# A change to a kernel

A Trainium2 kernel in raw Bass. Each change is traced through the code before it is run; then its result is given, and at the end why.

## The inputs

From the reference program:

~~~python
D_MODEL = 1024
BATCH = 1
SEQ = 1024
DEPTH = 1
GLA_HEADS = 4
GLA_KEY_DIM = D_MODEL // 2
GLA_VALUE_DIM = D_MODEL
GLA_HEAD_K = GLA_KEY_DIM // GLA_HEADS
GLA_HEAD_V = GLA_VALUE_DIM // GLA_HEADS
GATE_RANK = 16
GATE_NORMALIZER = 16.0
CHUNK = 64
POOL_GROUPS = 4
POOL_WIDTH = D_MODEL // 2
POOL_GROUP_W = POOL_WIDTH // POOL_GROUPS
POOL_OUT_GROUP_W = D_MODEL // POOL_GROUPS
POOL_WINDOWS = (2, 4, 8, 16)
N_BRANCHES = 2
D_FF = -(-8 * D_MODEL // (3 * 256)) * 256
IN_WIDTH = 2 * GLA_KEY_DIM + 2 * GLA_VALUE_DIM + 2 * GATE_RANK + POOL_WIDTH + N_BRANCHES * D_MODEL
EPS = 1e-6
ML_HEADS = 4
ML_QK = 64
ML_V = 128
ML_CONV = 4
ML_CHUNK = 64
MLA_HEADS = 8
MLA_NOPE = 64
MLA_ROPE = 32
MLA_V = 64
MLA_Q_RANK = 256
MLA_KV_RANK = 128
ROPE_THETA = 10000.0
Q_BLOCK = 128
D_FF_2 = 4 * D_MODEL
ML_WIDTH = ML_HEADS * ML_V
MLA_WIDTH = MLA_HEADS * MLA_V
MIX_WIDTH = ML_WIDTH + MLA_WIDTH
QK_COLS = 2 * ML_HEADS * ML_QK
GATE_COLS = 2 * ML_HEADS
_drawn_inputs = setup_inputs
def setup_inputs(seed=0):
    out = dict(first_inputs(seed))
    for name, value in second_inputs(seed + 1).items():
        if name != "x":
            out[name + "_2"] = value
    return out
def setup_inputs(seed=0):
    import zlib
    import numpy as np
    out = dict(_drawn_inputs(seed))
    spreads = {}
    factors = {'b_decay_fwd': 3.6,
     'b_decay_bwd': 3.493,
     'conv_b_2': 23.009,
     'q_norm_2': 6.955,
     'kv_norm_2': 4.3,
     'ml_head_norm_2': 8.0}
    for name, (base, spread) in spreads.items():
        noise = np.random.default_rng([zlib.crc32(name.encode()), seed]).standard_normal(out[name].shape)
        drawn = base * np.exp(spread * noise) if base else spread * noise
        out[name] = jnp.asarray(drawn.astype(out[name].dtype))
    for name, factor in factors.items():
        out[name] = (out[name] * factor).astype(out[name].dtype)
    return out
~~~

## The kernel

This version passes the check below. Parts that the changes do not touch are left out, as marked.

~~~python
import itertools
from contextlib import ExitStack
import concourse.bass as bass
from concourse import mybir
ALU = mybir.AluOpType
ACT = mybir.ActivationFunctionType
AX = mybir.AxisListType
F32 = mybir.dt.float32
F32R = mybir.dt.float32r
I32 = mybir.dt.int32
BF16 = mybir.dt.bfloat16
P = 128
# ... lines 13 to 15 left out
HALF = 512
EPS = 1e-6
GH = 4
C = T // P
D_FF = 2816
D_FF2 = 4096
BIG = 3.0e38
# ... lines 23 to 36 left out
U_WO = U_YA + KT
U_IN2 = U_WO + KT
N_IN2 = 17
U_QKV = U_IN2 + N_IN2
U_WO2 = U_QKV + 16
U_END = U_WO2 + 2 + 2 * (KT - 2)
NORMS = [("mix", 8), ("ffn", 8), ("final", 8), ("mix2", 0), ("post_mix", 8),
         ("post_mix_b", 6), ("mlp", 0), ("post_mlp", 8)]
NORM_AT = {}
SQ_BASE = {}
_b = 0
for _i, (_name, _n) in enumerate(NORMS):
    NORM_AT[_name] = _i
    SQ_BASE[_name] = _b
    _b += _n
THREE = {U_IN2 + 4} | {U_QKV + 2 * h for h in range(8)}
LANDED = []
_c = [0, 0]
for _u in range(U_END):
    _c[_u % 2] += 48 if _u in THREE else 16
    LANDED.append(_c[_u % 2])
ORDER = (0, 1, 2, 3, 4, 5, 6)
FIRST = (0, 4, 6, 1, 3, 2, 5)
PARTED = (6, 1, 2, 3, 5)
BANK = (0, 1, 2, 3, 0, 2, 3)
RING = 4
HALF1 = (4, 4, 3)
PAIRS1 = [(c, t) for c in range(3) for t in range(HALF1[c])]
# ... lines 65 to 114 left out
class Step:
    def __init__(self, c, s=0, i=0):
        self.c, self.s, self.i = c, s, i
    def __add__(self, k):
        return Step(self.c + k, self.s, self.i)
    def times(self, m, plus=0):
        v = self.c * m + plus
        return self.i * (self.s * m) + v if self.s else v
    @property
    def par(self):
        return self.c % 2
    def nth(self, plus=0):
        v = self.c // 2 + 1 + plus
        return self.i * (self.s // 2) + v if self.s else v
    def landed(self):
        return self.i * (8 * self.s) + LANDED[self.c] if self.s else LANDED[self.c]
SEMS = ("p_norm pt_out w_hi w_split unit_done sq_done sq_added norm_sum norm_mean rstd_ready hi_ready lo_ready "
# ... lines 132 to 135 left out
        "o_lo wpool_loaded u_loaded yb_ready gates_sig merged_hi pool_consts pool_step "
        "pooled_ready merged_lo yb_scaled merged_ready g_again h_times y_made fin_done "
        "mla_loaded latent_hi rope_sin kr_copied vh_tok p_ready mixa_hi ang_step "
        "latent_lo cs_moved lat_loaded side_sq lat_sum lat_mean lat_rstd lat_normed q_copied q_a q_rope rs_inv mixa_lo s_stat "
        "vh_t s_ready pt_ready pv_ready gates_loaded conv_loaded mv_loaded om_loaded "
        "f_log mq_stored  qk_back w_summed num_copied den_ready hsq_sum conv_silu mv_tok om_sig st_exp h_sq h_rstd mixm_hi ml_consts w_ready "
        "m_step g_step conv_step st_w h_step mixm_lo am_t mv_t st_ready ho_ready "
        "y_scaled x_added out_t out_ev x3_turned x3_out").split()
PAIRED = ("x_loaded o_back gab_loaded  r_stored stored unit_out w_landed x_back x1_spilled").split()
# ... lines 145 to 149 left out
         "out_row": ("kdt_ready", 8), "x3_squared": ("g_step", 24), "x3_summed": ("conv_step", 16), "qk_high": ("yb_ready", 8),
         "qk_low": ("yb_scaled", 8), "s_masked": ("o_sum", 8),
         "x3_last_spilled": ("mv_loaded", 64)}
LATER_PAIRED = {"sw_landed": ("gab_loaded", (128, 128)), "hid_stored": ("o_back", (80, 16)),
                "x3_back": ("x_loaded", (16, 16)), "x3_spilled": ("x1_spilled", (64, 64))}
OPERANDS = (("r_loaded", 64), ("v_loaded", 64), ("qk_loaded", 128), ("o_stored", 96), ("u_loaded", 64),
            ("gla_loaded", 48), ("wpool_loaded", 16))
ROWS_LATER = (("conv_loaded", 16), ("mla_loaded", 32))
X1_BACK = (("sc_fwd", 4), ("sc_tile", 4), ("vt_ready", 8), ("o_ready", 8))
N_HID1 = len(PAIRS1)
BEFORE2 = {"b_hi": 12, "b_lo": 12, "t_made": 17, "t_hi": 16, "t_lo": 16, "h_floor": 3 * N_HID1,
           "h_square": 4 * N_HID1, "h_mixed": 4 * N_HID1,
           "hid_stored": (32 * ((N_HID1 + 1) // 2), 32 * (N_HID1 // 2))}
def two_block_kernel(nc, A, out):
    ctx = ExitStack()
    def dram(name, shape):
# ... lines 166 to 174 left out
    w_ukv = A["w_ukv_2"][0].rearrange("(k p) n -> p k n", p=P)
# ... lines 176 to 189 left out
    with ctx:
        def sb(name, shape, dt=F32, c=ctx):
            return c.enter_context(nc.sbuf_tensor(name, shape, dt))
        S = {n: ctx.enter_context(nc.semaphore(n)) for n in SEMS}
# ... lines 194 to 210 left out
        S["r_bc_loaded"] = [ctx.enter_context(nc.semaphore(f"r_bc_loaded{i}")) for i in range(4)]
        S["r_bc_loaded"] += [S[earlier] for earlier, _ in ROWS_LATER]
        PS = [ctx.enter_context(nc.psum_tensor(f"ps{i}", [P, T], F32)) for i in range(4)]
        acc = sb("acc", [P, KT, T])
        raw = sb("w_raw", [P, 2, KT * P])
        whi = sb("w_hi_t", [P, 2, KT * P], F32R)
        wlo = sb("w_lo_t", [P, 2, KT * P], F32R)
# ... lines 218 to 221 left out
        ones = sb("ones", [P, P])
        maskb = sb("maskb", [P, P])
# ... lines 224 to 255 left out
        m2hi = sb("m2hi", [P, KT, T], F32R, s_m2)
        m2lo = sb("m2lo", [P, KT, T], F32R, s_m2)
# ... lines 258 to 261 left out
        with ExitStack() as s:
            kT = sb("kT", [P, 8, T], F32, s)
            Vt = sb("Vt", [P, C, 8, 64], F32, s)
# ... lines 265 to 296 left out
        first_, u2a, u2b, u3_ = [at(f"s_{n}", [P, HALF], kb) for n, kb in
# ... lines 298 to 317 left out
        lrT = ssq[0:32, :]
        block = ctx.enter_context(nc.Block())
        def load_unit(sp, u, src, nk=KT, parts=None):
            if u.c >= 2:
                sp.wait_ge(S["w_split"], u.times(1, -1))
# ... lines 323 to 328 stand in the diff
            pool.wait_ge(S["w_landed"][u.par], u.landed())
            if u.c >= 2:
                pool.wait_ge(S["unit_done"], u.times(1, -1))
            pool.tensor_tensor(h, r, ones[:, 0:1].to_broadcast([P, n]), ALU.mult).then_inc(S["w_hi"], 1)
            pool.wait_ge(S["w_hi"], u.times(1, 1))
            pool.tensor_tensor(lo, r, h.bitcast(F32), ALU.subtract).then_inc(S["w_split"], 1)
        def split_hi(act, u):
            act.wait_ge(S["w_landed"][u.par], u.landed())
            act.wait_ge(S["unit_done"], u.times(1, -1))
            act.activation(whi[:, u.par, :], raw[:, u.par, :], ACT.Copy).then_inc(S["w_hi"], 1)
        def split_lo(pool, u):
            pool.wait_ge(S["w_hi"], u.times(1, 1))
            pool.tensor_tensor(wlo[:, u.par, :], raw[:, u.par, :], whi[:, u.par, :].bitcast(F32), ALU.subtract)\
                .then_inc(S["w_split"], 1)
        def mm_unit(pe, u, xhi, xlo, nk=KT, wait_k=None, pair=None, to=None, ks=None, w=None, begin=True, end=True,
                    halves=(0, 1), back=-1):
            pe.wait_ge(S["w_split"], u.times(1, 1))
            if pair is not None:
                pe.wait_ge(S["unit_out"][(u.c - 1) % 2], nth(u.c - 1))
            elif u.c >= 2:
                pe.wait_ge(S["unit_out"][u.par], u.nth(back))
            out = PS[u.par if pair is None else pair] if to is None else to
            ks = ks or tuple(range(nk))
            hi, lo = w or (whi[:, u.par, :], wlo[:, u.par, :])
            for k in ks:
                if wait_k:
                    wait_k(k)
                w_h, w_l = hi[:, k * P:(k + 1) * P], lo[:, k * P:(k + 1) * P]
                for n, (w, x) in enumerate(((w_h, xhi), (w_h, xlo), (w_l, xhi))):
                    for b in halves:
                        mm = pe.matmul(out[:, b * HALF:(b + 1) * HALF], w,
                                       x[:, k, b * HALF:(b + 1) * HALF],
                                       start=(begin and k == ks[0] and n == 0),
                                       stop=(end and k == ks[-1] and n == 2))
            if end:
                mm.then_inc(S["unit_done"], 1)
# ... lines 365 to 381 left out
        def sum_tokens(pe, pair, tiles):
            for c in range(C):
                for k, src in enumerate(tiles):
                    mm = pe.matmul(PS[pair][:, c * P:(c + 1) * P], src[:, c * P:(c + 1) * P], ones[:, :],
                                   start=(k == 0), stop=(k == len(tiles) - 1))
            return mm
        def spread_tokens(pe, pair, diagonal):
            for b in range(2):
                mm = pe.matmul(PS[pair][:, b * HALF:(b + 1) * HALF], ones[:, :],
                               diagonal[:, b * HALF:(b + 1) * HALF], start=True, stop=True)
            return mm
        def diagonal(dve, out, i):
            return dve.tensor_tensor(by_tile(out), ident[:, :].rearrange("p (o t) -> p o t", o=1)
                                     .to_broadcast([P, C, P]), tok(i).to_broadcast([P, C, P]), ALU.mult)
        def norm_sum(pe, name, nk, ps=2):
            pe.wait_ge(S["sq_added"], SQ_BASE[name] + nk)
# ... lines 398 to 401 left out
        def norm_mean(dve, name, nk, ps=2):
            n = NORM_AT[name] + 1
            dve.wait_ge(S["norm_sum"], 2 * n - 1)
            dve.tensor_scalar(tok(0), by_tile(PS[ps][:, :])[:, :, 0:1], 1.0 / (nk * P), EPS, ALU.mult, ALU.add)\
# ... lines 406 to 410 left out
        def norm_root(act, name, dst, ps=2):
            act.wait_ge(S["norm_sum"], 2 * (NORM_AT[name] + 1))
            act.activation(dst, PS[ps][:, :], ACT.Sqrt).then_inc(S["rstd_ready"], 1)
        def spread_at(pe, name, k0=3):
            return lambda k: norm_spread(pe, name) if k == k0 else None
        def scale_hi(act, k, src, g, hi):
            act.activation(hi[:, k, :], src, ACT.Copy, scale=g).then_inc(S["hi_ready"], 1)
        def scale_lo(dve, at, k, src, g, hi, lo):
            dve.wait_ge(S["hi_ready"], at + k + 1)
            dve.scalar_tensor_tensor(out=lo[:, k, :], in0=src, scalar=g, in1=hi[:, k, :].bitcast(F32),
                                     op0=ALU.mult, op1=ALU.subtract).then_inc(S["lo_ready"], 1)
        OPERAND = {"mix": 0, "mix2": 8}
        def norm_act(act, name, ready, g=None, hi=None, src=acc, nk=KT, dst=rstd):
            for k in range(nk):
                ready(act, k)
                if hi is not None:
                    scale_hi(act, k, src[:, k, :], col(g, k), hi)
# ... lines 428 to 442 left out
        def store_dve(dve, u, first, before, pair=None):
            dve.wait_ge(S["unit_done"], u.times(1, 1))
# ... lines 445 to 449 left out
        def store_act(act, u, dst):
            act.wait_ge(S["unit_out"][u.par], u.nth())
            act.dma_start(dst, stage[:, u.par, :]).then_inc(S["stored"][u.par], 16)
# ... lines 453 to 460 left out
        def start_pool(pool):
            pool.memset(ident[:, :], 0.0).then_inc(S["consts_ready"], 1)
            pool.memset(ones[:, :], 1.0).then_inc(S["consts_ready"], 1)
            pool.memset(maskb[:, :], 1.0).then_inc(S["consts_ready"], 1)
            pool.memset(negm[:, :], 0.0).then_inc(S["consts_ready"], 1)
            pool.wait_ge(S["consts_ready"], 4)
            pool.affine_select(out=ident[:, :], in_=ident[:, :], compare_op=ALU.not_equal, fill=1.0, base=0,
                               pattern=[[-1, P]], channel_multiplier=1).then_inc(S["consts_ready"], 1)
            pool.affine_select(out=maskb[:, :], in_=maskb[:, :], compare_op=ALU.is_gt, fill=0.0, base=0,
                               pattern=[[-1, P]], channel_multiplier=1).then_inc(S["consts_ready"], 1)
            pool.affine_select(out=negm[:, :], in_=negm[:, :], compare_op=ALU.is_ge, fill=-BIG, base=0,
                               pattern=[[-1, P]], channel_multiplier=1).then_inc(S["consts_ready"], 1)
# ... lines 473 to 485 left out
        def start_pe(pe):
            pe.wait_ge(S["consts_ready"], N_CONST)
            for h in range(2):
# ... lines 489 to 492 left out
                for k in range(KT):
# ... lines 494 to 497 left out
                    for c in range(4):
                        tr = pe.transpose(bank[:, c * P:(c + 1) * P],
                                          xin[:, 4 * h + c, k * P:(k + 1) * P], ident[:, :])
                    tr.then_inc(S["xt_tr"], 1)
        def start_act(act):
            for h in range(2):
                if h == 1:
                    act.wait_ge(S["vec_t"], 1)
                    act.activation(cols[:, :], PS[2][:, 0:NVEC], ACT.Copy).then_inc(S["cols_ready"], 1)
# ... lines 507 to 530 left out
        def in_pe(pe):
            def do(e, u, c0, j, r0=None):
                first = j == 0
                mm_unit(e, u, h1hi, h1lo, wait_k=lo_wait(e, "mix") if first else
# ... lines 535 to 611 left out
        def gla_pe(pe):
# ... lines 613 to 623 left out
            def turn_v(h):
# ... lines 625 to 627 left out
                for half in range(2):
# ... lines 629 to 633 left out
                    for c in range(4):
                        for e in range(2):
                            tr = pe.transpose(PS[2 + half][:, c * 256 + e * P:c * 256 + (e + 1) * P],
                                              gv[:, e, (4 * half + c) * P:(4 * half + c + 1) * P], ident[:, :])
                    tr.then_inc(S["vt_ready"], 1)
# ... lines 639 to 650 left out
            def turn_k(h, d):
# ... lines 652 to 656 left out
                for c in range(C):
                    tr = pe.transpose(PS[2][:, c * P:(c + 1) * P], kd[:, c * P:(c + 1) * P], ident[:, :])
                tr.then_inc(S["kdt_ready"], 1)
# ... lines 660 to 691 left out
            def mid_unit(h, i, amid=None):
# ... lines 693 to 699 left out
                mm_unit(pe, u, h1hi, h1lo, to=PS[mid_bank(i)], wait_k=amid)
# ... lines 701 to 718 left out
        def high_o(act, k):
            if k < 6:
                act.wait_ge(S["o_back"][k // 5], 16 if k == 5 else 80)
            act.activation(m2hi[:, k, :], oback[k], ACT.Copy).then_inc(S["o_hi"], 1)
# ... lines 723 to 934 left out
        def merge_sp(sp):
            sp.wait_ge(S["unit_done"], N_IN)
# ... lines 937 to 989 left out
        def merge_act(act):
# ... lines 991 to 998 left out
            for j in range(KT):
# ... lines 1000 to 1002 left out
                act.activation(m1hi[:, j, :], stage[:, j % 2, :], ACT.Copy).then_inc(S["merged_hi"], 1)
        def merge_dve(dve):
# ... lines 1005 to 1035 left out
            def split_lo(j):
                dve.wait_ge(S["merged_hi"], j + 1)
                dve.tensor_tensor(m1lo[:, j, :], stage[:, j % 2, :], m1hi[:, j, :].bitcast(F32), ALU.subtract)\
                   .then_inc(S["merged_lo"], 1)
            pool(0)
            for j in range(KT):
                a, b = gab[j % 2]
                u = Step(U_YA + j)
                dve.wait_ge(S["unit_done"], u.times(1, 1))
# ... lines 1045 to 1058 left out
        def wo_sp(sp):
# ... lines 1060 to 1068 left out
            for k in range(4, KT):
                if k == 6:
                    sp.wait_ge(S["w_split"], U_WO + KT)
                if k == 7:
                    sp.wait_ge(S["unit_done"], U_WO + KT)
# ... lines 1074 to 1080 left out
        def wo_pe(pe):
            for j in range(KT):
# ... lines 1083 to 1085 left out
                mm_unit(pe, u, m1hi, m1lo, to=PS[2 + u.par],
                        wait_k=(lambda k: pe.wait_ge(S["merged_lo"], k + 1)) if j == 0 else None)
# ... lines 1088 to 1099 left out
        def wo_act(act):
            for k in range(KT):
# ... lines 1102 to 1110 left out
                if k == 0:
                    act.wait_ge(S["merged_lo"], KT)
# ... lines 1113 to 1123 left out
        def y_act(act, k):
# ... lines 1125 to 1127 left out
            else:
                act.wait_ge(S["unit_done"], U_WO + KT)
            act.activation(y_of(k), acc[:, 4 + k, H2], ACT.Copy, scale=gain1(4 + k)).then_inc(S["y_made"], 1)
        def t2_act(act, k):
            act.wait_ge(*count("t_made", made("T2", k)))
            act.activation(hi_of(0, 1)[:, k, :], acc[:, k, H1], ACT.Copy).then_inc(S["t_hi"], 1)
        def add_dve(dve, u, j, ps):
            dve.wait_ge(S["unit_done"], u.times(1, 1))
# ... lines 1136 to 1200 left out
        def t34_hi(act, i, k):
            r, what = ((2, "T3"), (5, "T4"))[i]
            act.wait_ge(*count("t_made", made(what, k)))
            act.activation(hi_of(0, r)[:, k, :], fresh_of(0, r)[:, k, :], ACT.Copy).then_inc(S["t_hi"], 1)
# ... lines 1205 to 1277 left out
        def f1_act(act):
# ... lines 1279 to 1290 left out
            for k in range(4):
                act.activation(hi_of(0, 6)[:, k, :], y_of(k), ACT.Copy).then_inc(S["b_hi"], 1)
# ... lines 1293 to 1437 left out
        def fin_hi(act, n):
# ... lines 1439 to 1441 left out
            act.activation(g1hi[:, k, :], acc[:, k, :], ACT.Copy, scale=gg[:, k:k + 1]).then_inc(S["hi_ready"], 1)
# ... lines 1443 to 1471 left out
        def in2_weights_pool(pool, i):
            u = Step(U_IN2 + i)
            if i == 0:
                pool.wait_ge(S["w_landed"][u.par], u.landed())
                pool.tensor_tensor(whi_in2[:, :], raw_in2[:, :], ones[:, 0:1].to_broadcast([P, KT * P]), ALU.mult)\
                    .then_inc(S["w_hi"], 1)
                pool.wait_ge(S["w_hi"], u.c + 1)
                pool.tensor_tensor(wlo_in2[:, :], raw_in2[:, :], whi_in2[:, :].bitcast(F32), ALU.subtract)\
                    .then_inc(S["w_split"], 1)
# ... lines 1481 to 1520 left out
        def in2_sp(sp):
            for j, t in enumerate(IN2_ORDER):
                if j == 0:
                    sp.wait_ge(*count("s_product", done(LAST[3], 6)))
                    sp.dma_start(raw_in2[:, :].rearrange("p (k c) -> p k c", k=KT),
                                 w_in2[:, :, IN2_COLS[t]:IN2_COLS[t] + P]).then_inc(S["w_landed"][par(U_IN2)], 16)
# ... lines 1527 to 1537 left out
                if j == 8:
                    for i in range(3, 5):
                        sp.wait_ge(S["stored"][(U_IN2 + i) % 2], stored2(i))
                    sp.dma_start(lat[:, :, :], tile_of(proj2, 13, 3)).then_inc(S["lat_loaded"], 16)
                    sp.dma_start(KR, proj2[16 * P + 64:17 * P, :]).then_inc(S["lat_loaded"], 16)
                if j == 12:
                    for i in range(7, 9):
                        sp.wait_ge(S["stored"][(U_IN2 + i) % 2], stored2(i))
# ... lines 1546 to 1550 left out
        def in2_pool(pool):
            for j in range(N_IN2):
                if j >= 2:
                    split_unit(pool, Step(U_IN2 + j))
                if j == 2:
                    pool.wait_ge(S["unit_done"], U_IN2 + 2)
                    pool.memset(cb[:, :, 0:3], 0.0).then_inc(S["ml_consts"], 1)
        def in2_pe(pe):
            pe.wait_ge(*count("s_post", posted(P1_LAST - 1, "12")))
            for j in range(N_IN2):
                if j == 0:
                    mm_unit(pe, Step(U_IN2), g1hi, g1lo, ks=FIN, w=(whi_in2, wlo_in2), wait_k=lambda k:
# ... lines 1563 to 1568 left out
                if j == 8:
                    pe.wait_ge(S["g_step"], 3 * C - 1)
                    pe.wait_ge(S["rstd_ready"], NORM_AT["mix2"] + 1)
                    for w, row in enumerate((arow, mrow)):
                        for i in range(C):
                            tr = pe.transpose(PS[2][:, 32 * w + 4 * i:32 * w + 4 * i + 4],
                                              row[:, i * P:(i + 1) * P], ident[0:4, 0:4])
                    tr.then_inc(S["am_t"], 1)
# ... lines 1577 to 1655 left out
        RP = slice(64, 128)
# ... lines 1657 to 1662 left out
        def angles(dve, part):
            if part == 0:
# ... lines 1665 to 1667 left out
                dve.tensor_scalar(CS, CS, ptab[RP, 0:1], None, ALU.mult).then_inc(S["ang_step"], 1)
# ... lines 1669 to 1681 left out
            dve.tensor_scalar(CSQ, CS, ptab[RP, 1:2], PI, ALU.add, ALU.min).then_inc(S["ang_step"], 1)
# ... lines 1683 to 1693 left out
        def rope_key(dve):
            dve.wait_ge(S["rope_sin"], 1)
            dve.tensor_scalar(CS, CS, ptab[RP, 2:3], None, ALU.mult).then_inc(S["ang_step"], 1)
# ... lines 1697 to 1702 left out
        def gates_sp(sp):
            sp.wait_ge(S["x_spilled"], 32)
            sp.wait_ge(S["stored"][U_IN2 % 2], stored2(0))
            sp.dma_start(CSQ.bitcast(I32), A["positions_2"].to_broadcast([64, T])).then_inc(S["mla_loaded"], 16)
# ... lines 1707 to 1739 left out
        def rows_dve(dve, J):
            dve.wait_ge(S["m_step"], 5)
            s = slice(J * P, T)
            b = slice(J * P, (J + 1) * P)
# ... lines 1744 to 1766 left out
        ROT, VTH = x4[:, 0, :], x4[:, 3, :]
        QK_SCALE = 96.0 ** -0.5
        qT = acc
        NQ = [(h, i) for h in range(8) for i in range(C)]
        def q_bank(h):
            return PS[h % 2 * 2]
# ... lines 1773 to 1782 stand in the diff
                    sp.dma_start(kT[RO, :, :], KROPE.rearrange("p (o t) -> p o t", o=1).to_broadcast([32, 8, T]))\
# ... lines 1784 to 1794 stand in the diff
            act.wait_ge(S["cs_moved"], 1)
            for h in range(8):
                uq, uk = Step(U_QKV + 2 * h), Step(U_QKV + 2 * h + 1)
                if h == 3:
                    act.wait_ge(S["mq_stored"], 64)
                act.wait_ge(S["unit_done"], uq.times(1, 1))
                act.activation(qT[NOPE, h, :], q_bank(h)[NOPE, :], ACT.Copy).then_inc(S["q_copied"], 1)
                act.wait_ge(S["unit_done"], uk.times(1, 1))
                act.activation(kT[NOPE, h, :], PS[uk.par][NOPE, :], ACT.Copy)
                if h:
                    act.wait_ge(S["vh_t"], h)
                act.activation(VTH[RP, :], PS[uk.par][RP, :], ACT.Copy).then_inc(S["unit_out"][uk.par], 1)
# ... lines 1807 to 1809 left out
            for n, (h, i) in enumerate(NQ):
# ... lines 1811 to 1822 left out
                if n >= 58 and n < 62:
                    log_weight_act(act, n - 58)
# ... lines 1825 to 1828 left out
        def pt_copy(act, n):
# ... lines 1830 to 1833 left out
            act.activation(x4[:, 2 + n % 2, 0:N], PS[2][:, 0:N], ACT.Copy).then_inc(S["pt_out"], 1)
        def half_of(q):
            t = slice(q % 2 * HALF, q % 2 * HALF + HALF)
            return 4 + q // 2, t, PS[3][:, t]
        def mixa(act, q):
            k, t, bank = half_of(q)
            act.wait_ge(S["pv_ready"], 16 * (q // 2) + (12, 16)[q % 2])
            act.activation(m2hi[:, k, t], bank, ACT.Copy).then_inc(S["mixa_hi"], 1)
        def mixa_low(dve, q):
            k, t, bank = half_of(q)
            dve.wait_ge(S["mixa_hi"], q + 1)
            dve.tensor_tensor(m2lo[:, k, t], bank, m2hi[:, k, t].bitcast(F32), ALU.subtract)\
               .then_inc(S["mixa_lo"], 1)
        def mla_dve(dve):
            dve.wait_ge(S["unit_done"], U_QKV)
            dve.wait_ge(S["ang_step"], 11)
            dve.tensor_copy(ROT[RP, :], CS).then_inc(S["cs_moved"], 1)
            dve.wait_ge(S["cs_moved"], 1)
            for h in range(8):
                uq = Step(U_QKV + 2 * h)
                q = q_bank(h)
                dve.wait_ge(S["unit_done"], uq.times(1, 1))
                if h:
                    dve.wait_ge(S["q_rope"], h)
# ... lines 1858 to 1864 left out
                dve.tensor_tensor(qT[RO, h, :], qT[RO, h, :], x4[RO, 1, :], ALU.add).then_inc(S["q_rope"], 1)
# ... lines 1866 to 1872 left out
            for n, (h, i) in enumerate(NQ):
# ... lines 1874 to 1877 left out
                dve.wait_ge(*count("s_masked", n + 1))
                dve.tensor_reduce(sm(n, 0), PS[n % 2][:, 0:N], AX.X, ALU.max).then_inc(S["s_stat"], 1)
                dve.wait_ge(S["s_stat"], 2 * n + 1)
                dve.tensor_scalar(sm(n, 1), sm(n, 0), -QK_SCALE, None, ALU.mult).then_inc(S["s_stat"], 1)
                if n:
# ... lines 1883 to 1888 stand in the diff
        def mla_pe(pe):
# ... lines 1890 to 1911 stand in the diff
                if i == 0:
                    pe.wait_ge(S["q_rope"], h + 1)
                if n >= 2:
                    pe.wait_ge(S["p_ready"], n - 1)
                for b in range(0, N, HALF):
# ... lines 1917 to 1920 left out
            def turn(n):
# ... lines 1922 to 1924 left out
                for j in range(NQ[n][1] + 1):
                    tr = pe.transpose(PS[2][:, j * P:(j + 1) * P], x4[:, n % 2, j * P:(j + 1) * P], ident[:, :])
                tr.then_inc(S["pt_ready"], 1)
            def values(n):
                h, i = NQ[n]
                if n == 0:
                    pe.wait_ge(S["vh_tok"], 8)
# ... lines 1932 to 1935 left out
                for j in range(i + 1):
                    mm = pe.matmul(o, Vt[:, j, h, :], x4[:, 2 + n % 2, j * P:(j + 1) * P], start=(j == 0), stop=(j == i))
                mm.then_inc(S["pv_ready"], 1)
            pe.wait_ge(S["unit_out"][par(U_QKV)], Step(U_QKV + 12).nth())
# ... lines 1940 to 1942 left out
            pe.wait_ge(S["unit_out"][par(U_QKV + 1)], Step(U_QKV + 15).nth())
            scores(1)
            pe.wait_ge(S["unit_out"][par(U_QKV)], Step(U_QKV + 14).nth())
# ... lines 1946 to 1956 left out
        NS = 4 * C
# ... lines 1958 to 1968 left out
        q_parts = [at("q_parts0", [P, T], 4, F32R)[:, :], m2hi[:, 3, :], at("q_parts2", [P, T], 56, F32R)[:, :],
                   at("q_parts3", [P, T], 195.5, F32R)[:, :]]
        k_high = [m2hi[:, 2, :], m2lo[:, 3, :], at("k_high2", [P, T], 64, F32R)[:, :],
                  at("k_high3", [P, T], 199.5, F32R)[:, :]]
        k_low = [at(f"k_low{h}", [P, T], kb, F32R) for h, kb in enumerate((60, 68, 183.5, 191.5))]
        UP, DOWN = slice(0, 64), slice(64, 128)
# ... lines 1975 to 1979 left out
        def head_hi(act, h, i):
# ... lines 1981 to 1984 left out
            act.activation((q_parts, k_high)[i][h], (head_q, head_k)[i][h], ACT.Copy)\
# ... lines 1986 to 1994 left out
        def mlstm_sp(sp):
# ... lines 1996 to 2000 left out
            for n in range(NS):
# ... lines 2002 to 2004 left out
                if n >= ER:
                    sp.wait_ge(S["st_w"], n - ER + 1)
                sp.dma_start(erow[n % ER][:, J * P:T],
                             r_d[J * 4 + h:J * 4 + h + 1, J * P:T].to_broadcast([P, T - J * P]))\
                  .then_inc(S["r_bc_loaded"][n % ER], 16)
# ... lines 2010 to 2023 left out
        def vtok_act(act, h):
# ... lines 2025 to 2027 left out
            act.activation(vtok2[:, h % 2, :, :], turned_at(h)[:, :].rearrange("p (c e) -> p c e", c=C), ACT.Copy)\
# ... lines 2029 to 2032 left out
        def num_act(act, h):
            act.wait_ge(S["ho_ready"], C * (h + 1))
            act.activation(sqb, PS[2][:, :], ACT.Square).then_inc(S["h_sq"], 1)
            act.activation(hn, PS[2][:, :], ACT.Copy).then_inc(S["num_copied"], 1)
        def root_act(act, h):
            act.wait_ge(S["h_step"], HS * h + 7)
            act.activation(tok(2), tok(2), ACT.Sqrt).then_inc(S["h_rstd"], 1)
        def high_act(act, h):
            act.wait_ge(S["h_step"], HS * h + 11)
# ... lines 2042 to 2051 stand in the diff
            vtok_act(act, 0)
# ... lines 2053 to 2060 stand in the diff
                    for i in range(2):
                        head_hi(act, 2 + n // 17, i)
                if J == 2:
                    gate_act(act, h)
                if h and J == 2:
# ... lines 2066 to 2072 left out
        def mlstm_pool(pool):
            def add(n):
# ... lines 2075 to 2078 left out
                if J == 0:
                    if h:
                        pool.wait_ge(S["den_ready"], h)
                    pool.tensor_tensor(wsum[:, :], Wt[:, n % 3, :], ones[:, 0:1].to_broadcast([P, T]), ALU.mult)\
                        .then_inc(S["w_summed"], 1)
                else:
# ... lines 2085 to 2100 stand in the diff
            for step in range(first, last + 1):
                if step > 1:
                    dve.wait_ge(S["h_step"], HS * h + step - 1)
                if step == 1:
                    dve.wait_ge(S["den_ready"], h + 1)
# ... lines 2106 to 2135 left out
        def low_dve(dve, h):
            dve.wait_ge(S["mixm_hi"], h + 1)
            dve.tensor_tensor(m2lo[:, h, :], hn, m2hi[:, h, :].bitcast(F32), ALU.subtract)\
               .then_inc(S["mixm_lo"], 1)
        def mlstm_dve(dve):
# ... lines 2141 to 2147 stand in the diff
                if n >= 3:
                    dve.wait_ge(S["ho_ready"], n - 2)
                    dve.wait_ge(S["w_summed"], n - 2)
# ... lines 2151 to 2156 stand in the diff
                    outputs(dve, h - 1, 1, 4)
                if h and J == 1:
                    outputs(dve, h - 1, 5, 7)
                if h and J == 2:
# ... lines 2161 to 2169 left out
        def turn_v(pe, h):
# ... lines 2171 to 2177 left out
            for c in range(C):
                tr = pe.transpose(turned_at(h)[:, c * P:(c + 1) * P], vTm[:, c * P:(c + 1) * P], ident[:, :])
            tr.then_inc(S["mv_t"], 1)
        def weight_scores(pe, n):
# ... lines 2182 to 2190 left out
            b = slice(J * P, (J + 1) * P)
            parts = [(a, e) for a, e in ((J * P, HALF), (max(J * P, HALF), T)) if a < e]
            for a, e in parts:
                pe.matmul(PS[n % 2][:, a:e], k_high[h][:, b], q_parts[h][:, a:e], start=True, stop=False)
            for a, e in parts:
# ... lines 2196 to 2204 left out
        def mlstm_pe(pe):
# ... lines 2206 to 2224 left out
            for n in range(NS):
# ... lines 2226 to 2233 left out
                if n + 2 < NS:
# ... lines 2235 to 2237 left out
        HT = (slice(0, HALF), slice(HALF, T))
# ... lines 2239 to 2249 left out
        def wo2_sp(sp):
            sp.wait_ge(S["st_ready"], NS)
# ... lines 2252 to 2259 left out
        def wo2_pe(pe):
# ... lines 2261 to 2283 left out
            pe.wait_ge(S["st_w"], NS)
            pe.wait_ge(S["mixa_lo"], 8)
            mm_unit(pe, first, m2hi, m2lo, ks=(4, 5, 6, 7, 0, 1, 2), wait_k=late, end=False)
            mm_unit(pe, second, m2hi, m2lo, ks=(4, 5, 6, 7), end=False)
            mm_unit(pe, first, m2hi, m2lo, ks=(3,), wait_k=late2, begin=False)
            mm_unit(pe, second, m2hi, m2lo, ks=(0, 1, 2, 3), begin=False)
            for n in range(2, len(TILES2)):
                j, t = TILES2[n]
                mm_unit(pe, Step(U_WO2 + n), m2hi, m2lo, halves=(t,), wait_k=between[n] if n in between else None)
# ... lines 2293 to 2308 left out
        def half_spread(pe, t):
            pe.wait_ge(S["norm_mean"], 3 * (NORM_AT[PM[t]] + 1))
            pe.matmul(PS[2][:, HT[t]], ones[:, :], ssq[:, HT[t]], start=True, stop=True).then_inc(S["norm_sum"], 1)
# ... lines 2312 to 2320 left out
        def x3_turn(pe, t, n):
# ... lines 2322 to 2325 left out
            for c in range(4):
                a = t * HALF + c * P
                tr = pe.transpose(PS[3][:, m % 2 * HALF + c * P:m % 2 * HALF + (c + 1) * P],
                                  acc[:, XO[t][n], a:a + P], ident[:, :])
            tr.then_inc(S["x3_turned"], 1)
        def wo2_act(act):
            def tile(n):
                j, t = TILES2[n]
                u = Step(U_WO2 + n)
                act.wait_ge(S["unit_done"], u.times(1, 1))
# ... lines 2336 to 2409 left out
            act.activation(p6_first[:, :], bank(P2, 6), ACT.Copy).then_inc(S["b_hi"], 1)
            parted_hi(act, 6)
            norm_root(act, "mlp", rstd2[:, :])
        def wo2_dve(dve):
# ... lines 2414 to 2419 left out
            def mean(t):
# ... lines 2421 to 2429 left out
                dve.tensor_tensor(by_tile(ssq[:, :])[:, c, :],
                                  ident[:, :].rearrange("p (o t) -> p o t", o=1).to_broadcast([P, 4, P]),
                                  tok(0)[:, c, :].to_broadcast([P, 4, P]), ALU.mult).then_inc(S["norm_mean"], 1)
# ... lines 2433 to 2551 left out
        def weight_sums(pool, p, which):
# ... lines 2553 to 2562 left out
            elif which == 2:
# ... lines 2564 to 2566 left out
                if p == 0:
                    pool.wait_ge(S["unit_done"], U_WO + KT)
# ... lines 2569 to 2577 left out
        def weight_hi(act, m):
# ... lines 2579 to 2587 left out
            if m in (0, 2):
                act.wait_ge(S["unit_done"], U_WO + KT - (1, None, 0)[m])
            if m == 1:
                act.wait_ge(S["merged_lo"], KT)
            if m == 3:
                act.wait_ge(S["sq_added"], SQ_BASE["ffn"] + KT)
            if M2 <= m < M2 + 2:
                act.wait_ge(S["unit_done"], U_END - 1 + m - M2)
# ... lines 2596 to 2599 left out
            act.activation(wshi[ring(m)][:, 0:n], weight_block(p, r), ACT.Copy).then_inc(S["sw_hi"], 1)
# ... lines 2601 to 2655 left out
        def parted_hi(act, r):
# ... lines 2657 to 2664 left out
            act.activation(hi_of(P2, r)[:, :, :], fresh_of(P2, r)[:, :, :], ACT.Copy).then_inc(S["t_hi"], 1)
# ... lines 2666 to 2670 left out
        def product(pe, m):
# ... lines 2672 to 2683 left out
            hi, lo = hi_of(p, r), lo_of(p, r)
# ... lines 2685 to 2690 left out
        def first_act(act, p):
# ... lines 2692 to 2694 left out
            act.activation(first_[:, :], bank(p, 0), ACT.Copy).then_inc(S["s_first"], 1)
# ... lines 2696 to 2741 left out
        def operand_hi(act, w, r):
            first = LAST[w] + 1
            act.wait_ge(*count("op_landed", r, 16 * w))
            act.activation(hi_of(first, r)[:, :, :], fresh_of(first, r)[:, :, :], ACT.Copy).then_inc(S["op_hi"], 1)
# ... lines 2746 to 2784 left out
        def hidden_store(sp, i, c, t):
            dst = hid_d[c * 28 * P:(c + 1) * 28 * P, :].rearrange("(r k p) t -> p r k t", r=7, k=4)[:, :, t, :]
            if i % 2 == 0:
                sp.dma_start(dst[:, 0:5, :], hb0[0][:, :, :]).then_inc(S["hid_stored"][0], 16)
                sp.dma_start(dst[:, 5:7, :], hb0[1][:, :, :]).then_inc(S["hid_stored"][0], 16)
            else:
                sp.dma_start(dst[:, 0:6, :], hb1[0][:, :, :]).then_inc(S["hid_stored"][1], 16)
                sp.dma_start(dst[:, 6:7, :], hb1[1][:, :, :]).then_inc(S["hid_stored"][1], 16)
# ... lines 2793 to 2813 left out
        def f2_sp(sp):
            x3_sp(sp, 0, 2)
            sp.wait_ge(S["w_split"], U_END)
            pair_weights(sp, P2)
            x3_sp(sp, 2, 6)
            sp.wait_ge(S["unit_done"], U_END)
# ... lines 2820 to 3050 left out
        def end_turn(pe, n):
# ... lines 3052 to 3057 left out
            for c in range(C):
                tr = pe.transpose(PS[n % 2][:, c * P:(c + 1) * P], src[:, c * P:(c + 1) * P], ident[:, :])
            tr.then_inc(S["out_t"], 1)
# ... lines 3061 to 3227 left out
~~~

## The check

Each version is built for the chip and then run in the instruction-level simulator with its race detector on. The run must end, and the outputs must be finite and agree with the reference within bounds. A version can fail by a data race, a semaphore race, a deadlock, NaN or inf, wrong values, a read of memory that it has not written, or a refusal by the build. The simulator fills memory that was never written with NaN and refuses most reads of bytes that still belong to an earlier tile.

## Change 1, to the kernel above

~~~diff
--- before.py
+++ after.py
@@ -323,6 +323,28 @@
             dst = raw[:, u.par, 0:nk * P].rearrange("p (k c) -> p k c", k=nk)
             for (a, b, s_) in parts or [(0, P, src)]:
                 sp.dma_start(dst[:, :, a:b], s_).then_inc(S["w_landed"][u.par], 16)
+        def head_unit(h, i):
+            nk = 2 - i
+            return Step(U_QKV + 2 * h + i), nk, slice(h % 4 * 2 * P, (h % 4 * 2 + nk) * P)
+        def load_head(sp, h, i, parts):
+            u, nk, s = head_unit(h, i)
+            if h in (0, 4):
+                sp.wait_ge(S["w_split"], u.times(1, -1))
+            dst = raw[:, u.par, s].rearrange("p (k c) -> p k c", k=nk)
+            for (a, b, s_) in parts:
+                sp.dma_start(dst[:, :, a:b], s_).then_inc(S["w_landed"][u.par], 16)
+        def split_head(pool, h, i):
+            u, nk, s = head_unit(h, i)
+            r, hi, lo = raw[:, u.par, s], whi[:, u.par, s], wlo[:, u.par, s]
+            pool.wait_ge(S["w_landed"][u.par], u.landed())
+            if h in (0, 4):
+                pool.wait_ge(S["unit_done"], u.times(1, -1))
+            pool.tensor_tensor(hi, r, ones[:, 0:1].to_broadcast([P, nk * P]), ALU.mult).then_inc(S["w_hi"], 1)
+            pool.wait_ge(S["w_hi"], u.times(1, 1))
+            pool.tensor_tensor(lo, r, hi.bitcast(F32), ALU.subtract).then_inc(S["w_split"], 1)
+        def head_weights(h, i):
+            u, nk, s = head_unit(h, i)
+            return whi[:, u.par, s], wlo[:, u.par, s]
         def split_unit(pool, u, nk=KT):
             n = nk * P
             r, h, lo = raw[:, u.par, 0:n], whi[:, u.par, 0:n], wlo[:, u.par, 0:n]
@@ -1773,10 +1795,10 @@
         def mla_sp(sp):
             for h in range(8):
                 q0 = h * 96
-                load_unit(sp, Step(U_QKV + 2 * h), None, 2, parts=[
+                load_head(sp, h, 0, [
                     (0, 96, w_uq[:, :, q0:q0 + 96]), (96, 112, w_uq[:, :, q0 + 80:q0 + 96]),
                     (112, 128, w_uq[:, :, q0 + 64:q0 + 80])])
-                load_unit(sp, Step(U_QKV + 2 * h + 1), w_ukv[:, :, h * P:(h + 1) * P], 1)
+                load_head(sp, h, 1, [(0, P, w_ukv[:, :, h * P:(h + 1) * P])])
                 if h == 2:
                     sp.wait_ge(S["unit_done"], U_QKV)
                     sp.wait_ge(S["ang_step"], 14)
@@ -1784,11 +1806,14 @@
                       .then_inc(S["kr_copied"], 16)
         def mla_pool(pool):
             for h in range(8):
-                split_unit(pool, Step(U_QKV + 2 * h), 2)
-                split_unit(pool, Step(U_QKV + 2 * h + 1), 1)
+                for i in range(2):
+                    split_head(pool, h, i)
+            pool.wait_ge(S["q_rope"], 8)
+        def turned_values(h):
+            return PS[3][:, h % 2 * HALF:h % 2 * HALF + HALF]
         def vt_act(act, h):
             act.wait_ge(S["vh_t"], h + 1)
-            act.activation(Vt[:, :, h, :], PS[3][:, 0:HALF].rearrange("p (c e) -> p c e", c=C), ACT.Copy)\
+            act.activation(Vt[:, :, h, :], turned_values(h).rearrange("p (c e) -> p c e", c=C), ACT.Copy)\
                .then_inc(S["vh_tok"], 1)
         def mla_act(act):
             act.wait_ge(S["unit_done"], U_QKV)
@@ -1883,6 +1908,8 @@
                     normalise(n - 1)
                 if n > 2 and (n - 3) % 16 in (11, 15):
                     mixa_low(dve, 2 * ((n - 3) // 16) + (n - 3) % 16 // 15)
+                if 54 <= n < 58:
+                    mask_dve(dve, n - 54)
                 if 52 <= n < 60 and n % 4 in (0, 1):
                     head_lo(dve, (n - 52) // 4, n % 2)
             normalise(63)
@@ -1890,22 +1917,23 @@
             def turn_values(h):
                 uk = Step(U_QKV + 2 * h + 1)
                 pe.wait_ge(S["unit_out"][uk.par], uk.nth())
-                if h:
-                    pe.wait_ge(S["vh_tok"], h)
-                else:
+                if h > 1:
+                    pe.wait_ge(S["vh_tok"], h - 1)
+                if h == 0:
                     pe.wait_ge(S["lat_rstd"], 2)
                 for c in range(C):
-                    tr = pe.transpose(PS[3][:, c * 64:(c + 1) * 64], VTH[RP, c * P:(c + 1) * P],
+                    tr = pe.transpose(turned_values(h)[:, c * 64:(c + 1) * 64], VTH[RP, c * P:(c + 1) * P],
                                       ident[RP, RP])
                 tr.then_inc(S["vh_t"], 1)
             pe.wait_ge(S["latent_lo"], 3)
             for h in range(8):
                 if h == 1:
                     pe.wait_ge(S["lat_rstd"], 2)
-                mm_unit(pe, Step(U_QKV + 2 * h), m2hi, m2lo, 2, to=q_bank(h), back=-2 if h else -1)
+                mm_unit(pe, Step(U_QKV + 2 * h), m2hi, m2lo, 2, to=q_bank(h), back=-2 if h else -1,
+                        w=head_weights(h, 0))
                 if h:
                     turn_values(h - 1)
-                mm_unit(pe, Step(U_QKV + 2 * h + 1), m2hi[:, 2:3, :], m2lo[:, 2:3, :], 1)
+                mm_unit(pe, Step(U_QKV + 2 * h + 1), m2hi[:, 2:3, :], m2lo[:, 2:3, :], 1, w=head_weights(h, 1))
             def scores(n):
                 h, i = NQ[n]
                 N = (i + 1) * P
@@ -2042,10 +2070,16 @@
             act.activation(m2hi[:, h, :], hn, ACT.Copy).then_inc(S["mixm_hi"], 1)
         ER = 6
         erow = [ering[:, i, :] for i in range(4)] + [acc[:, 6, :], acc[:, 7, :]]
+        def mask_dve(dve, n):
+            J = n % C
+            dve.wait_ge(S["r_bc_loaded"][n % ER],
+                        16 * (n // ER + 1) + (0 if n % ER < 4 else ROWS_LATER[n % ER - 4][1]))
+            blk = erow[n % ER][:, J * P:(J + 1) * P]
+            dve.scalar_tensor_tensor(out=blk, in0=maskb[:, :], scalar=-BIG, in1=blk, op0=ALU.mult, op1=ALU.add)\
+               .then_inc(S["w_ready"], 1)
         def log_weight_act(act, n):
             h, J = n // C, n % C
-            act.wait_ge(S["r_bc_loaded"][n % ER],
-                        16 * (n // ER + 1) + (0 if n % ER < 4 else ROWS_LATER[n % ER - 4][1]))
+            act.wait_ge(S["w_ready"], n + 1)
             act.activation(erow[n % ER][:, J * P:T], erow[n % ER][:, J * P:T], ACT.Exp,
                            bias=acol[:, 4 * J + h:4 * J + h + 1]).then_inc(S["st_exp"], 1)
         def mlstm_act(act):
@@ -2053,8 +2087,8 @@
             mixa(act, 7)
             for n in range(NS):
                 h, J = n // C, n % C
-                if 4 <= n + 1 < NS:
-                    log_weight_act(act, n + 1)
+                if 4 <= n + 2 < NS:
+                    log_weight_act(act, n + 2)
                 if h and J == 0:
                     num_act(act, h - 1)
                 if n in (9, 17):
@@ -2085,16 +2119,7 @@
                     pool.wait_ge(S["w_summed"], n)
                     pool.tensor_tensor(wsum[:, J * P:T], wsum[:, J * P:T], Wt[:, n % 3, J * P:T], ALU.add)\
                         .then_inc(S["w_summed"], 1)
-            def select(n):
-                J = n % C
-                pool.wait_ge(S["st_exp"], n + 1)
-                blk = erow[n % ER][:, J * P:(J + 1) * P]
-                pool.affine_select(out=blk, in_=blk, compare_op=ALU.is_ge, fill=0.0, base=0,
-                                   pattern=[[1, P]], channel_multiplier=-1).then_inc(S["w_ready"], 1)
-            select(0)
             for n in range(NS):
-                if n + 1 < NS:
-                    select(n + 1)
                 add(n)
         def outputs(dve, h, first, last):
             den, em = by_tile(PS[3][:, :])[:, :, 0:1], emcol[:, h:32:4].rearrange("p (c o) -> p c o", o=1)
@@ -2141,7 +2166,7 @@
             for n in range(NS):
                 h, J = n // C, n % C
                 s = slice(J * P, T)
-                dve.wait_ge(S["w_ready"], n + 1)
+                dve.wait_ge(S["st_exp"], n + 1)
                 dve.wait_ge(S["st_ready"], n + 1)
                 if n == 2:
                     dve.wait_ge(S["pv_ready"], 64)
@@ -2151,6 +2176,8 @@
                 dve.scalar_tensor_tensor(out=Wt[:, n % 3, s], in0=PS[n % 2][:, s], scalar=0.125,
                                          in1=erow[n % ER][:, s], op0=ALU.mult, op1=ALU.mult)\
                    .then_inc(S["st_w"], 1)
+                if 4 <= n + 3 < NS:
+                    mask_dve(dve, n + 3)
                 if n == 1:
                     mixa_low(dve, 7)
                 if h and J == 0:
~~~

### Trace

1. The diff, hunk by hunk.
 - New helpers `head_unit`, `load_head`, `split_head` and `head_weights`. They put head h in columns `h % 4 * 2 * P` onward of `raw`, `whi` and `wlo`, and use `w_landed`, `w_split`, `w_hi` and `unit_done`.
 - `mla_sp`: both loads of each head go through `load_head`.
 - `mla_pool`: splits through `split_head`, plus a final wait on `q_rope` 8. `turned_values` alternates between the halves of `PS[3]`; `vt_act` reads that half.
 - `mla_dve`: `mask_dve` for 0..3 at n = 54..57.
 - `turn_values`: wait becomes `vh_tok >= h - 1` for h > 1. `mm_unit` receives `w=head_weights(...)`.
 - New `mask_dve` on `erow`, incrementing `w_ready`. `log_weight_act` waits for `w_ready`.
 - `mlstm_act` runs `log_weight_act` at n + 2 instead of n + 1.
 - `mlstm_pool` loses `select`.
 - `mlstm_dve` waits for `st_exp` and adds `mask_dve(n + 3)`.

2. Column ranges. For i = 0, nk = 2: h = 0 gives 0:256, h = 3 gives 768:1024, h = 4 gives 0:256 again. For i = 1, nk = 1: h = 3 gives 768:896. Each parity row is KT*P wide with KT = 8, so 1024 columns contain these. Units U_QKV+2h share one parity and U_QKV+2h+1 the other. `mm_unit` cuts `hi[:, k*P:(k+1)*P]` for k < nk inside the passed slice. Bounds close.

3. Overwriting of `raw`. At h = 0 the SP waits `w_split >= u - 1`, so the split of unit u-2, the last reader of that parity, is done. Heads 1..3 load into columns last read by that unit or earlier. At h = 4, `w_split >= U_QKV+7` (i = 0) and `>= U_QKV+8` (i = 1) cover the splits of head 3, hence of heads 0..3. Heads 5..7 follow on the same queue. No write-after-read fault.

4. Overwriting of `whi`/`wlo`. `split_head` waits `unit_done >= u - 1` at h = 0 and 4. At h = 4, i = 0 this means U_QKV+6 has finished, so heads 0..3 of that parity are consumed. At h = 0 the last in2 unit of the parity is done. Closes.

5. What does the landing wait mean now? The two lines are `sp.dma_start(dst[:, :, a:b], s_).then_inc(S["w_landed"][u.par], 16)` and `pool.wait_ge(S["w_landed"][u.par], u.landed())`. Let B be the parity's count before the first query unit. `THREE` gives each query unit 48, so head 0 waits B+48, head 1 B+96, head 2 B+144, head 3 B+192.
 In the old `load_unit`, head 1's load waited `w_split >= u - 1`, which is head 0's split, and that split had waited B+48. Only one unit was therefore in flight per semaphore.
 In `load_head` the wait stands under `if h in (0, 4)`. The SP issues head 0's three query DMAs, head 0's value DMA (other parity), then head 1's three query DMAs, with no printed wait between. Head 2's follow as well; the waits on `unit_done` and `ang_step` under `if h == 2` come after head 2's loads.

6. Can other increments meet the wait at B+48? Six DMAs, worth 96, are in flight on one semaphore. The Trainium skill's DMA page says that each of up to 16 engines posts its own +1 and that completion is not FIFO per issuing engine. It warns that with two DMAs in flight on one semaphore a wait for the first can pass on early completions of the second; one semaphore is needed per in-flight slot. For instance 40 from head 0's DMAs plus 8 from head 1's makes B+48, and the Pool then reads columns 0:256 of `raw` before all have landed. Nothing closes this: the queue is the same, but queue order is not completion order. The value parity has the same form, steps of 16: B'+16 can be met partly by head 1's DMA. Heads 4..7 repeat it after the one wait at h = 4.

7. Could a wait elsewhere hold the SP between head 0 and head 1? The body of `mla_sp` prints `load_head` twice, then `if h == 2`. The loop has no other wait before head 1. The finding stands.

8. `PS[3]` halves. `turned_values(0)` is columns 0:512 (one 2 KiB bank), `turned_values(1)` is 512:1024 (the next). Transposing h = 2 reuses half 0 and waits `vh_tok >= 1`, the copy of head 0; h = 7 waits 6, the copy of head 5. PE and ACT on different halves use different banks. The first use of half 1 follows `lat_rstd >= 2`, passed earlier by the PE. Closes. `VTH` is still guarded by `vh_t >= h`.

9. Mask values. `maskb` starts at 1 and keeps 1 where p - c > 0, with fill 0 elsewhere. The removed `select` kept c - p >= 0 and filled 0 for p > c. Adding -3e38 there before `Exp` gives 0, and elsewhere adds zero. -3e38 is finite in fp32, with ordinary row values. Equivalent.

10. Order of masks. `mask_dve` m gives `w_ready` m+1; masks 0..3 come at n = 54..57, the exponentials 0..3 at n = 58..61. Then mask m is issued at DVE trip m-3 and its exponential at ACT trip m-2. First trip: DVE n = 1 masks 4, ACT n = 2 does exponential 4, and DVE n = 4 waits `st_exp >= 5`. Middle: mask 12 at DVE trip 9 needs load 12, whose SP wait is `st_w >= 7`, already given. Last: mask 31 at trip 28, exponential 31 at ACT trip 29. No cycle in the printed lines. Whether the first four row loads can arrive by n = 54 rests on left-out SP lines.

11. Slot reuse. Load m waits `st_w >= m - 5`, the last read of slot m-6, and mask m waits the load's slot count, with `ROWS_LATER` bases for slots 4 and 5. The exponential waits the mask, and the product waits the exponential. One load per semaphore is in flight here. `w_ready` no longer orders the Pool, but the Pool's `add` touches only `Wt` and `wsum`; the new wait on `q_rope` stands before mLSTM. Closes.

12. Weighing. Slices, PSUM halves, mask arithmetic and the DVE/ACT pipeline close on printed lines. The landing count does not: from head 1 on, several loads share `w_landed[par]` while the Pool waits for intermediate totals. This holds on every schedule because the required ordering edge is absent. The unordered read of `raw` is its consequence; the ambiguous wait is met first. The forecast is a semaphore race on `w_landed` at the head splits.

Verdict before the run: it fails with a semaphore race (chance of passing: 7 in 100).

### Result

The version failed with a semaphore race.

~~~text
SemaphoreRace: SP (I-713) increments semaphore 241:w_landed0 from 672 to 688 and is not ordered after Pool (I-2075)'s wait for it >= 672, which can be met by SP (I-708) (incremented it to 640), SP (I-709) (incremented it to 656), SP (I-710) (incremented it to 672) and also by SP (I-709) (incremented it to 656), SP (I-710) (incremented it to 672) and this update: on hardware the wait may pass after either.
~~~

## Trying a fix

Steps 5 and 6 found this. Pool's `I-2075` waits for 672, head 0's total; `I-708` to `I-710` supply it, but `I-713`, likely head 1's first query load, can too. `load_head` must order every load after its parity's previous landing, values included, without restoring the split wait.

~~~diff
--- before.py
+++ after.py
@@ -331,4 +331,6 @@
             if h in (0, 4):
                 sp.wait_ge(S["w_split"], u.times(1, -1))
+            else:
+                sp.wait_ge(S["w_landed"][u.par], Step(u.c - 2).landed())
             dst = raw[:, u.par, s].rearrange("p (k c) -> p k c", k=nk)
             for (a, b, s_) in parts:
~~~

Each later load is now issued after the full previous landing total of its parity, so its increments follow those that Pool's wait counted. At heads 0 and 4 the split wait gives that order. SP waits only for transfers already issued, so no cycle arises. The four column slots still let loads run ahead of splits. Left-out aliases of the wider weight columns, and the arrival of the first row loads before `mask_dve`, could still hide a second fault. Chance of passing: 82 in 100.

The patched version passed the check.

The run confirms that the patched version passes; it was not run on a chip. The patch cures the fault: within a parity, one head's load group is in flight, while the four column slots still let loads run ahead of splits. It gives up overlapping landings of neighbouring heads on a parity. The same line covers the value loads, which no run tested alone. The forecast's risks from left-out lines were guesses, and none showed.

## Why change 1 failed

A wait for an intermediate count is safe when each increment that it did not count is ordered after the wait, or after the increments that it counted; here neither order existed. The message shows the missing order, and the Trainium skill's DMA page warns of the same hazard for two DMAs in flight on one semaphore. Before the change `load_unit` waited on `w_split` for the previous unit of the parity. By that page a chip could be harmed too, reading `raw` before it lands.

The trace in hindsight. The forecast was right, decided by step 6.
- Step 5, "with no printed wait between", is false. Head 0's value load also waits under `if h in (0, 4)`, for `w_split >= U_QKV`; that does not include head 0's split. Step 7 repeats the slip with "The loop has no other wait before head 1".
- Step 6, "Six DMAs, worth 96", undercounts: nothing printed holds the loads of heads 2 and 3 until head 0's have landed, so twelve query DMAs worth 192 can be outstanding. "after the one wait at h = 4" is false: there are two, for U_QKV+7 and U_QKV+8.
- Step 11, "touches only `Wt` and `wsum`", is false: `add` also reads `ones`.

The result settles the shared count on `w_landed0`. The value parity is not named. Step 10 left the first row loads to unprinted SP lines; the patched version completes with that code unchanged.

To carry over. When a DMA prefetch is deepened by giving each load its own columns, check that the wait which kept one load group in flight per semaphore survives, or that another takes its place, that each load in flight has its own semaphore, or that only the total of all the loads in flight is waited for: separate buffers do not make an intermediate count on a shared semaphore unambiguous.
